# A change to a kernel

A Trainium2 kernel in raw Bass. Each change is traced through the code before it is run; then its result is given, and at the end why.

## The inputs

From the reference program:

~~~python
D_MODEL = 1024
BATCH = 1
SEQ = 256
DEPTH = 1
DA_GROUPS = ((128, 1), (512, 4), (2048, 16))
DA_HEADS = 4
DA_HEAD_DIM = 128
DA_WIDTH = DA_HEADS * DA_HEAD_DIM
DA_BLOCK = 128
GLA_HEADS = 4
GLA_KEY_DIM = D_MODEL // 2
GLA_VALUE_DIM = D_MODEL
GLA_DK = GLA_KEY_DIM // GLA_HEADS
GLA_DV = GLA_VALUE_DIM // GLA_HEADS
GLA_GATE_RANK = 16
GLA_GATE_NORMALIZER = 16.0
GLA_CHUNK = 64
N_EXPERTS = 32
TOP_K = 4
D_FF = D_MODEL
SWIGLU_ALPHA = 1.702
SWIGLU_LIMIT = 7.0
MOE_BLOCK = 128
RMS_EPS = 1e-5
NEG_INF = -1e30
IN_SPLITS = (3 * len(DA_GROUPS) * DA_WIDTH, GLA_KEY_DIM, GLA_KEY_DIM, GLA_VALUE_DIM,
             GLA_VALUE_DIM, GLA_GATE_RANK, 2 * D_MODEL)
IN_WIDTH = sum(IN_SPLITS)
IN_OFFSETS = tuple(sum(IN_SPLITS[:i + 1]) for i in range(len(IN_SPLITS) - 1))
kernel_name = "hybrid_dilated_gla_moe_block"
_drawn_inputs = setup_inputs
def setup_inputs(seed: int = 0) -> dict:
    key = jax.random.key(seed)
    ks = jax.random.split(key, 17)
    f32 = jnp.float32
    def nrm(k, shape, fan_in):
        return jax.random.normal(k, shape, f32) * (fan_in ** -0.5)
    def gain(k, shape):
        return 1.0 + 0.02 * jax.random.normal(k, shape, f32)
    def small(k, shape, scale):
        return scale * jax.random.normal(k, shape, f32)
    return {
        'x': jax.random.normal(ks[0], (BATCH, SEQ, D_MODEL), f32),
        'ln1_w': gain(ks[1], (DEPTH, D_MODEL)),
        'w_in': nrm(ks[2], (DEPTH, D_MODEL, IN_WIDTH), D_MODEL),
        'w_gk2': nrm(ks[3], (DEPTH, GLA_GATE_RANK, GLA_KEY_DIM), GLA_GATE_RANK),
        'b_gk2': small(ks[4], (DEPTH, GLA_KEY_DIM), 0.1),
        'gla_norm_w': gain(ks[5], (DEPTH, GLA_DV)),
        'w_proj_a': nrm(ks[6], (DEPTH, DA_WIDTH, D_MODEL), DA_WIDTH),
        'w_proj_b': nrm(ks[7], (DEPTH, GLA_VALUE_DIM, D_MODEL), GLA_VALUE_DIM),
        'w_out': nrm(ks[8], (DEPTH, D_MODEL, D_MODEL), D_MODEL),
        'ln2_w': gain(ks[9], (DEPTH, D_MODEL)),
        'w_router': nrm(ks[10], (DEPTH, D_MODEL, N_EXPERTS), D_MODEL),
        'b_router': small(ks[11], (DEPTH, N_EXPERTS), 0.01),
        'w_up': nrm(ks[12], (DEPTH, N_EXPERTS, D_MODEL, 2 * D_FF), D_MODEL),
        'b_up': small(ks[13], (DEPTH, N_EXPERTS, 2 * D_FF), 0.02),
        'w_down': nrm(ks[14], (DEPTH, N_EXPERTS, D_FF, D_MODEL), D_FF),
        'b_down': small(ks[15], (DEPTH, N_EXPERTS, D_MODEL), 0.02),
        'lnf_w': gain(ks[16], (D_MODEL,)),
    }
def setup_inputs(seed=0):
    import zlib
    import numpy as np
    out = dict(_drawn_inputs(seed))
    spreads = {}
    factors = {'b_up': 5.306, 'b_down': 6.133, 'lnf_w': 2.859}
    for name, (base, spread) in spreads.items():
        noise = np.random.default_rng([zlib.crc32(name.encode()), seed]).standard_normal(out[name].shape)
        drawn = base * np.exp(spread * noise) if base else spread * noise
        out[name] = __import__('jax').numpy.asarray(drawn.astype(out[name].dtype))
    for name, factor in factors.items():
        out[name] = (out[name] * factor).astype(out[name].dtype)
    return out
~~~

## The kernel

This version passes the check below. Parts that the changes do not touch are left out, as marked.

~~~python
from contextlib import ExitStack
import concourse.bass as bass
from concourse import mybir
ALU = mybir.AluOpType
ACT = mybir.ActivationFunctionType
AX_X = mybir.AxisListType.X
F32 = mybir.dt.float32
F32R = mybir.dt.float32r
BF16 = mybir.dt.bfloat16
I32 = mybir.dt.int32
P = 128
D = 1024
SEQ = 256
TT = SEQ // P
KT = D // P
GROUPS = ((128, 1), (512, 4), (2048, 16))
NG = len(GROUPS)
NH = 4
DK = 128
DV = 256
CH = 64
NCH = SEQ // CH
RANK = 16
GLR_PARTS = 4
E = 32
TOPK = 4
CAP = 64
# ... lines 28 to 34 left out
QKV_CHUNKS = 3 * NG
C_GQ, C_GK, C_GV, C_GOG, C_MERGE, C_PA, C_PB, C_WO, DENSE = 9, 10, 11, 13, 15, 19, 20, 22, 24
UNITS = 2 * DENSE
PROJ_UNITS = 2 * C_PA
U_PA, U_PB, U_WO = 2 * C_PA, 2 * C_PB, 2 * C_WO
# ... lines 40 to 42 left out
HP = P // 2
# ... lines 44 to 48 left out
SPLITS = 3
# ... lines 50 to 63 left out
S_GLR, S_Z, S_GL, S_GLA, S_OBT = 15, 25, 29, 30, 35
def layer(nc, x, ln1_w, w_in, w_gk2, b_gk2, gla_norm_w, w_proj_a, w_proj_b, w_out,
          ln2_w, w_router, b_router, w_up, b_up, w_down, b_down, lnf_w, out):
    ctx = ExitStack()
    with ctx:
        def sb(name, shape, dt=F32):
            return ctx.enter_context(nc.sbuf_tensor(name, shape, dt))
        def sem(name):
            return ctx.enter_context(nc.semaphore(name))
# ... lines 73 to 78 left out
        h_sb = sb("h_sb", [P, TT, D])
        xnT = sb("xnT", [P, KT, SEQ])
# ... lines 81 to 119 left out
        gk2_head = [arena[32 * h:32 * h + RANK, T0 + 3328:T0 + 3328 + DK] for h in range(NH)]
# ... lines 121 to 130 left out
        sel_g = at(M0 + 1920, 2 * TT * CAP).rearrange("p (t s) -> p t s", t=TT)
# ... lines 132 to 135 left out
        sel0 = sel_g[:, :, 0:CAP]
        selT = moe_r("selT", [P, 2, SEQ], 2 * SEQ)
# ... lines 138 to 141 left out
        gates = at(M0 + 1344, TT * NEXT).rearrange("p (t n) -> p t n", t=TT)
        selT_f = at(M0 + 1664, SEQ)
        shared = sb("shared", [P, 1088])
        masks = shared[:, 0:ROW_COLS // 2].bitcast(BF16)
        gla_w = shared[:, 576:576 + DV]
# ... lines 147 to 152 stand in the diff
        slot_no = sb("slot_no", [P, P])
        pick = sb("pick", [P, NEXT])
        vec_r = sb("vec_r", [KT + NH, P])
        vecT = sb("vecT", [P, 2 * KT + NH])
# ... lines 157 to 162 stand in the diff
        epsc = sb("epsc", [P, 1])
        ssq = sb("ssq", [P, 2])
        ssq4 = sb("ssq4", [P, TT, 3])
        warm = sb("warm", [P, 2])
        slot_no1 = sb("slot_no1", [P, CAP])
# ... lines 168 to 190 left out
        sel = sb("sel", [P, TT, CAP], BF16)
        g_slot = sb("g_slot", [P, 2])
        pickL = sb("pickL", [P, UNROLL, CAP], BF16)
        ones64 = sb("ones64", [P, CAP])
        banks = ctx.enter_context(nc.psum_tensor("ps", [P, 8, 512], F32))
        ps = [banks[:, i, :] for i in range(8)]
        slot_loaded = [sem(f"slot_loaded{i}") for i in range(RING)]
        chunk_in = [sem(f"chunk_in{i}") for i in range(PLACES)]
        chunk_used, half_used = sem("chunk_used"), sem("half_used")
        early_in = [sem(f"early_in{i}") for i in range(6)]
        ln2P_in, second_half_in = sem("ln2P_in"), sem("second_half_in")
        x_in = [sem(f"x_in{t}") for t in range(TT)]
        last_part_in, last_half_in, ln1_in, ln1_ps, xs_ok = (
            sem(n) for n in ("last_part_in", "last_half_in", "ln1_in", "ln1_ps", "xs_ok"))
        part_in = [sem(f"part_in{c}") for c in range(DENSE_RING + 3)] + [second_half_in]
        vec_in, glr_in, bias_in, router_in, glaw_in, lnf_in = (
            sem(n) for n in ("vec_in", "glr_in", "bias_in", "router_in", "glaw_in", "lnf_in"))
        ident_ok, dist_ok, const_ok, mask_ok = (sem(n) for n in ("ident_ok", "dist_ok", "const_ok", "mask_ok"))
        vecT_ps, vecT_ok = sem("vecT_ps"), sem("vecT_ok")
        early_ok, ssq_ok, sq1_ok, root_ok, rstd_ok, diag_ok, xT_ps = (
            sem(n) for n in ("early_ok", "ssq_ok", "sq1_ok", "root_ok", "rstd_ok", "diag_ok", "xT_ps"))
        w_part_ok = sem("w_part_ok")
        w_high_ok, w_low_ok, x_high_ok, x_low_ok = (
            sem(n) for n in ("w_high_ok", "w_low_ok", "x_high_ok", "x_low_ok"))
        proj_done, proj_out, tile_done = sem("proj_done"), sem("proj_out"), sem("tile_done")
        added = sem("added")
        oa_high_ok, oa_low_ok, ob_low_ok, mixed_low_ok = (
# ... lines 218 to 225 stand in the diff
            sem(n) for n in ("sig_ok", "o_ssq", "o_root", "o_norm", "obT_ps", "obT_ok"))
        h2_ok, h2_ssq, h2_root, h2_rstd, xs2_ok, x2T_ps, x2T_ok = (
            sem(n) for n in ("h2_ok", "h2_ssq", "h2_root", "h2_rstd", "xs2_ok",
                             "x2T_ps", "x2T_ok"))
        hi_ok, mid_ok = sem("hi_ok"), sem("mid_ok")
        low_ok = [sem(f"low_ok{t}") for t in range(TT)]
        res_ok = [sem(f"res_ok{t}") for t in range(TT)]
        wo_half, part_ok, sel0_ok, xin_half_ps, xin_half_ok = (
            sem(n) for n in ("wo_half", "part_ok", "sel0_ok", "xin_half_ps", "xin_half_ok"))
        lg_ps, lg_shift, lg_exp, taken_ok, count_ps, turns_ok = (
            sem(n) for n in ("lg_ps", "lg_shift", "lg_exp", "taken_ok", "count_ps", "turns_ok"))
        resets_ok, ssq4_ok = sem("resets_ok"), sem("ssq4_ok")
        sel_g_ok = sem("sel_g_ok")
        sel_ok, pick_ok, xin_ps, xin_ok, selT_ps, selT_out, selT_ok = (
            sem(n) for n in ("sel_ok", "pick_ok", "xin_ps", "xin_ok", "selT_ps", "selT_out", "selT_ok"))
        glu_ok, sig_done, act_ok, actT_ps, actT_ok = (
            sem(n) for n in ("glu_ok", "sig_done", "act_ok", "actT_ps", "actT_ok"))
        y_out, y_ok = sem("y_out"), sem("y_ok")
        last_root, stored = sem("last_root"), sem("stored")
        a_tile, mix_ok, mixT_ps, mix_high_ok = (sem(n) for n in ("a_tile", "mix_ok", "mixT_ps", "mix_high_ok"))
        last_rstd, out_ok = sem("last_rstd"), sem("out_ok")
        sum_ps, last_sq, scaled_ok, normed_ok = (
            sem(n) for n in ("sum_ps", "last_sq", "scaled_ok", "normed_ok"))
        SUM_BANK = (6, 7, 4, 5)
        dve_step, dve_turn, act_step = (sem(n) for n in ("dve_step", "dve_turn", "act_step"))
# ... lines 251 to 337 left out
        def glr_part(g):
            return glrT[0:RANK, :] if g == 0 else xnT[0:RANK, 2 + g, :]
        @block.sync
        def _(sp):
            for t in range(TT):
                sp.dma_start(h_sb[:, t, :], x[0, t * P:t * P + P, :]).then_inc(x_in[t], 16)
            def small_loads():
                sp.dma_start(vec_r[0:KT, :], ln2_w[0].rearrange("(k p) -> k p", p=P)).then_inc(vec_in, 16)
                sp.dma_start(vec_r[KT:KT + NH, :], b_gk2[0].rearrange("(k p) -> k p", p=P)).then_inc(vec_in, 16)
                sp.dma_start(glr_w[:, :, :],
                             w_in[0].rearrange("(k p) n -> p k n", p=P)[:, :, GLR_COL:GLR_COL + RANK]).then_inc(glr_in, 16)
                for h in range(NH):
                    sp.dma_start(gk2_head[h], w_gk2[0][:, h * DK:h * DK + DK]).then_inc(glr_in, 16)
                sp.dma_start(router_w[:, :, :], w_router[0].rearrange("(k p) n -> p k n", p=P)).then_inc(router_in, 16)
# ... lines 352 to 357 left out
            for c in range(DENSE):
                if c == DENSE_RING:
                    sp.dma_start(bias_f[:, 0:2 * D], b_up[0]).then_inc(bias_in, 16)
                    sp.dma_start(bias_f[:, 2 * D:3 * D], b_down[0]).then_inc(bias_in, 16)
# ... lines 362 to 393 left out
            for n in range(SPLITS):
# ... lines 395 to 398 left out
                sp.wait_ge(proj_done, UNITS - SPLITS + n + 1)
# ... lines 400 to 489 left out
            sp.dma_start(lnf, lnf_w.rearrange("(a n) -> a n", a=1).broadcast_to([P, D])).then_inc(lnf_in, 16)
# ... lines 491 to 496 left out
        def _(pool):
            pool.memset(ident[:, :], 0.0).then_inc(ident_ok, 1)
            pool.wait_ge(ident_ok, 1)
            pool.affine_select(out=ident[:, :], in_=ident[:, :], compare_op=ALU.not_equal, fill=1.0, base=0,
                               pattern=[[-1, P]], channel_multiplier=1).then_inc(ident_ok, 1)
            pool.iota(dist[:, 0:P], [[-1, P]], base=0, channel_multiplier=2).then_inc(dist_ok, 1)
            pool.iota(dist[:, P:384], [[-1, SEQ]], base=P, channel_multiplier=2).then_inc(dist_ok, 1)
            pool.iota(dist[:, 384:448], [[-2, HP]], base=0, channel_multiplier=2).then_inc(dist_ok, 1)
            pool.iota(dist[:, 448:576], [[-2, P]], base=P, channel_multiplier=2).then_inc(dist_ok, 1)
            pool.iota(pick_i, [[-1, NEXT]], base=2 * NEXT, channel_multiplier=1).then_inc(dist_ok, 1)
            pool.iota(slot_no[:, :], [[0, 2], [1, CAP]], base=0, channel_multiplier=0,
# ... lines 508 to 519 left out
            pool.iota(slot_no1[:, :], [[1, CAP]], base=1, channel_multiplier=0,
                      allow_small_or_imprecise_dtypes=True).then_inc(const_ok, 1)
            pool.wait_ge(const_ok, 9)
            for g in range(NG - 1):
                pool.memset(probT_far[HP:P, g, :, 0, :], 0.0).then_inc(mask_ok, 1)
            pool.wait_ge(dist_ok, 5)
            pool.tensor_scalar(dist[HP:P, 0:384], dist[HP:P, 0:384], 1 - P, None, ALU.add).then_inc(mask_ok, 1)
            pool.tensor_scalar(dist[HP:P, 384:576], dist[HP:P, 384:576], -P, None, ALU.add).then_inc(mask_ok, 1)
            pool.wait_ge(mask_ok, 4)
            centred = dmod[:, 0:384]
            pool.tensor_scalar(centred, dist[:, 0:384], -HP, None, ALU.add).then_inc(mask_ok, 1)
            pool.wait_ge(mask_ok, 5)
            pool.tensor_tensor(centred, centred, centred, ALU.mult).then_inc(mask_ok, 1)
            pool.wait_ge(mask_ok, 6)
            for cols, d in zip(NEAR_COLS, (slice(0, P), slice(P, 384))):
                pool.tensor_scalar(masks[:, cols], dmod[:, d], float(HP * HP), NEG, ALU.is_gt, ALU.mult).then_inc(mask_ok, 1)
            pool.wait_ge(dist_ok, 4 + NG)
            for g in range(1, NG):
# ... lines 538 to 551 stand in the diff
        def _(act):
            act.dma_start(ln1_r, ln1_w[0].rearrange("(k p) -> k p", p=P)).then_inc(ln1_in, 16)
            act.wait_ge(early_ok, 2)
            act.activation(warm[:, 0:1], epsc[:, 0:1], ACT.Sqrt)
            for t in range(TT):
                act.wait_ge(x_in[t], 16)
                act.activation(xs[:, t, SQ_COLS[t]:D], h_sb[:, t, SQ_COLS[t]:D], ACT.Square,
# ... lines 559 to 561 left out
                act.activation(rstd[:, t:t + 1], ssq[:, t:t + 1], ACT.Sqrt, bias=ssq4[:, t, 0:1], scale=1.0 / D)\
                   .then_inc(root_ok, 1)
            def w_high(u):
                c = u // 2
                if c < DENSE_RING:
                    act.wait_ge(slot_loaded[c] if u % 2 else part_in[c], 16)
                elif u % 2 == 0:
                    act.wait_ge(slot_loaded[c % DENSE_RING], 16 * (c // DENSE_RING + 1))
                if u >= SPLITS:
                    act.wait_ge(proj_done, u - SPLITS + 1)
                act.activation(split_w(u, 0), half_chunk(u), ACT.Copy).then_inc(w_high_ok, 1)
            act.wait_ge(part_in[0], 16)
            act.activation(split_w(0, 0)[:, 0:2, :], half_chunk(0)[:, 0:2, :], ACT.Copy).then_inc(w_part_ok, 1)
            act.wait_ge(lnf_in, 16)
            act.activation(split_w(0, 0)[:, 2:4, :], half_chunk(0)[:, 2:4, :], ACT.Copy).then_inc(w_high_ok, 1)
            act.wait_ge(rstd_ok, 2)
            for t in range(TT):
                act.activation(xs[:, t, 512:D], h_sb[:, t, 512:D], ACT.Copy, scale=rstd[:, t:t + 1]).then_inc(xs_ok, 1)
            act.wait_ge(x_high_ok, 2)
            for k in range(4, KT):
                act.wait_ge(xT_ps, k // 2 + 1)
                act.activation(x_split[:, 0, k, :], ps[2 + k // 2][:, k % 2 * SEQ:k % 2 * SEQ + SEQ], ACT.Copy,
# ... lines 584 to 586 left out
            def projection_out(u):
                c, s = u // 2, u % 2
                if c in NATURAL:
                    if s == 0:
                        return
                    for t in range(TT):
# ... lines 593 to 605 left out
                        act.activation(dst, ps[t][:, :], ACT.Copy).then_inc(proj_out, 1)
                    return
                if c == 0:
                    if s == 0:
                        return
                    for b in range(2):
# ... lines 612 to 615 left out
                        act.activation(qkT[:, c, 0, 2 * b:2 * b + 2, :], ps[b][:, :].rearrange("p (h t) -> p h t", h=2),
                                       ACT.Copy).then_inc(proj_out, 1)
# ... lines 618 to 629 left out
            def probT_out(h):
                act.wait_ge(at_pT_ps, h + 1)
                act.activation(probT_near, ps[6][:, 0:3 * P], ACT.Copy).then_inc(at_pT, 1)
                for g in range(NG - 1):
                    act.activation(probT_far[0:HP, g, :, 0, :],
                                   ps[6][g * HP:g * HP + HP, 3 * P:4 * P].rearrange("p (c j) -> p c j", c=2), ACT.Copy)\
                       .then_inc(at_pT, 1)
                act.activation(probT_far[:, :, :, 1, :], ps[7][:, 0:SEQ].rearrange("p (g c j) -> p g c j", g=NG - 1, c=2),
                               ACT.Copy).then_inc(at_pT, 1)
            def gate_log():
                act.wait_ge(gl_abs, 1)
                act.activation(t2, t2, ACT.Exp, scale=-1.0).then_inc(act_step, 1)
                act.wait_ge(act_step, 1)
                act.activation(t2, t2, ACT.Ln, bias=1.0).then_inc(gl_log, 1)
            def gate_exp():
                act.wait_ge(gl_cum, 1)
                act.activation(t2, t3, ACT.Exp, scale=1.0 / 16.0).then_inc(gl_e, 1)
                act.activation(t4, t3, ACT.Exp, scale=-1.0 / 16.0).then_inc(gl_e, 1)
                act.wait_ge(gl_diff, 1)
                act.activation(t1, t1, ACT.Exp, scale=1.0 / 16.0).then_inc(gl_e, 1)
            def cross_out():
                act.wait_ge(cross_ps, 1)
                act.activation(crossT, ps[6][:, :].rearrange("p (h t) -> p h t", h=NH), ACT.Copy).then_inc(cross_ok, 1)
            def o_evac(t):
# ... lines 654 to 656 left out
                for half in range(2):
                    act.activation(g_o[:, t, half * 512:half * 512 + 512], ps[O_BANK[t][half]][:, :], ACT.Copy)\
                       .then_inc(o_out, 1)
            for u in range(UNITS):
                if u < PROJ_UNITS:
                    projection_out(u)
# ... lines 663 to 670 stand in the diff
                if u >= S_ATT and u < S_ATT + 2 * NH:
                    h, odd = (u - S_ATT) // 2, (u - S_ATT) % 2
                    if odd:
                        probT_out(h)
                        if h + 1 < NH:
                            softmax_exp(h + 1)
# ... lines 677 to 689 stand in the diff
                    cross_out()
                if u == S_GLA:
                    act.wait_ge(proj_out, act_outs(2 * C_MERGE))
                    act.activation(g_o[:, :, :], gog[:, :, :], ACT.Sigmoid).then_inc(sig_ok, 1)
                if u == S_GLA + 1:
# ... lines 695 to 700 left out
                if u == S_OBT:
                    act.wait_ge(oa_low_ok, 1)
                    for j, bank in enumerate((3, 4, 5, 2)):
                        act.wait_ge(obT_ps, j + 1)
                        act.activation(ob_high[:, 2 * j:2 * j + 2, :],
                                       ps[bank][:, :].rearrange("p (k t) -> p k t", k=2), ACT.Copy).then_inc(obT_ok, 1)
                if u == S_OBT - 1:
                    act.wait_ge(o_norm, TT * NH)
                    act.activation(oa_split[:, 0, :, :], oaT[:, :, :], ACT.Copy).then_inc(oa_high_ok, 1)
            act.activation(warm[:, 0:1], epsc[:, 0:1], ACT.Sqrt)
            def squares(n):
                t, first, cols = SHARE[n]
# ... lines 713 to 720 stand in the diff
            squares(4)
            act.wait_ge(ssq4_ok, 5)
            act.wait_ge(part_ok, 1)
            act.activation(rstd[:, 1:2], ssq4[:, 1, 2:3], ACT.Sqrt, bias=ssq[:, 1:2], scale=1.0 / D).then_inc(h2_root, 1)
            for t in range(TT):
                act.wait_ge(h2_rstd, t + 1)
                act.activation(xs2[:, t, :].rearrange("q (c s p) -> q c s p", c=2, s=4),
                               h_sb[:, t, :].rearrange("q (c p s) -> q c s p", c=2, s=4), ACT.Copy,
                               scale=rstd[:, t:t + 1]).then_inc(xs2_ok, 1)
                act.wait_ge(xs2_ok, t + 1)
                act.activation(xs2p[:, 0, t, :], xs2[:, t, :], ACT.Copy).then_inc(hi_ok, 1)
# ... lines 732 to 734 left out
            for t in range(TT):
                act.wait_ge(res_ok[t], 1)
                act.activation(xs2p[:, 1, t, :], xs2[:, t, :], ACT.Copy).then_inc(mid_ok, 1)
            act.wait_ge(turns_ok, 1)
            last_turn = act.value_load(turns_i[0:1, 0:1], min_val=TURNS - 1, max_val=TURNS * MAX_ROUNDS - 1)
            def one_hot_out(n1, par, bank=0):
                act.wait_ge(selT_ps, n1)
                act.wait_ge(selT_ok, n1)
                act.activation(selT_f[:, :], ps[bank][:, 0:SEQ], ACT.Copy, accum_out=g_slot[:, par:par + 1])\
# ... lines 744 to 747 left out
            def expert_act(i, u):
# ... lines 749 to 751 left out
                act.activation(actT, ps[2][:, :], ACT.Copy).then_inc(actT_ok, 1)
# ... lines 753 to 767 left out
            act.activation(actT, ps[2][:, :], ACT.Copy).then_inc(actT_ok, 1)
# ... lines 769 to 771 left out
            act.activation(act_last, ps[2][:, :], ACT.Copy).then_inc(actT_ok, 1)
# ... lines 773 to 776 left out
            act.activation(y_split[:, 0, :], ps[3][:, :], ACT.Copy, scale=g_slot[:, 0:1]).then_inc(y_out, 1)
            act.wait_ge(chunk_used, last_turn * TURN_CHUNKS + down_end(UNROLL - 1, True))
            act.wait_ge(selT_out, n_last(4))
            act.activation(y_last[:, 0, :], ps[1][:, :], ACT.Copy, scale=g_slot[:, 1:2]).then_inc(y_out, 1)
# ... lines 781 to 794 left out
            act.activation(h_sb[:, 1, 512:D], h_sb[:, 1, 512:D], ACT.Copy, scale=rstd[:, 1:2]).then_inc(normed_ok, 1)
            act.wait_ge(normed_ok, 1)
            act.dma_start(out[0].rearrange("(t p) c -> p t c", p=P)[:, 1, 512:D], h_sb[:, 1, 512:D]).then_inc(stored, 16)
            act.wait_ge(stored, 16 * 4)
        @block.vector
        def _(dve):
            steps = [0]
# ... lines 802 to 804 left out
            def then(ins):
                steps[0] += 1
                ins.then_inc(dve_step, 1)
                dve.wait_ge(dve_step, steps[0])
            dve.memset(ones[:, :], 1.0).then_inc(early_ok, 1)
            dve.memset(epsc[:, :], EPS).then_inc(early_ok, 1)
            def x_inverse(t):
# ... lines 812 to 814 left out
                dve.tensor_scalar(diag[:, t, :], ident[:, :], rstd[:, t:t + 1], None, ALU.mult).then_inc(diag_ok, 1)
            def x_squares(t):
                dve.wait_ge(x_in[t], 16)
                dve.tensor_tensor_reduce(xs[:, t, 0:SQ_COLS[t]], h_sb[:, t, 0:SQ_COLS[t]], h_sb[:, t, 0:SQ_COLS[t]],
                                         1.0 / D, EPS, ALU.mult, ALU.add, ssq4[:, t, 0:1]).then_inc(ssq_ok, 1)
            x_squares(0)
            dve.wait_ge(ident_ok, 2)
# ... lines 822 to 873 left out
            def share_T(n):
                t, first, cols = SHARE[n]
                at_col = 256 if n == 4 else 0
                return t, first // P, cols // P, ps[B_BANK[min(n, 3)]][:, at_col:at_col + cols]
            def router_side(n):
                t, k, tiles, bank = share_T(n)
                dve.wait_ge(x2T_ps, n + 1)
                dve.tensor_tensor(xnT[:, k:k + tiles, t * P:t * P + P], bank.rearrange("p (k t) -> p k t", k=tiles),
                                  ln2T[:, k:k + tiles].unsqueeze(2).broadcast_to([P, tiles, P]), ALU.mult)\
                   .then_inc(x2T_ok, 1)
            def residual(n):
                t, first, cols = SHARE[n]
                if t == 0:
                    dve.wait_ge(tile_done, tiles_done(C_WO + n // 2))
                elif n == 3:
                    dve.wait_ge(wo_half, 1)
                else:
                    dve.wait_ge(proj_done, U_WO + 2 if n == 1 else UNITS)
                part = h_sb[:, t, first:first + cols]
                dve.tensor_tensor(part, ps[WO_BANK[n]][:, 0:cols], part, ALU.add)\
                   .then_inc(h2_ok, 1)
            def top_four(t):
                dve.wait_ge(lg_ps, t + 1)
                then(dve.scalar_tensor_tensor(out=logit(t), in0=ps[6][:, t * E:t * E + E],
                                              scalar=rstd[:, t:t + 1], in1=router_b[:, :],
                                              op0=ALU.mult, op1=ALU.add))
                then(dve.max(ranked[:, t, 0:8], logit(t)))
                fourth = ranked[:, t, TOPK - 1:TOPK]
                step(dve.scalar_tensor_tensor(out=tied[:, t, :], in0=ranked[:, t, :], scalar=fourth, in1=unit[:, :],
                                              op0=ALU.is_equal, op1=ALU.mult))
                step(dve.tensor_scalar(taken[:, t, :], logit(t), fourth, -1.0, ALU.is_ge, ALU.add))
                dve.wait_ge(dve_step, steps[0] - 1)
                step(dve.tensor_tensor_scan(n_tied[:, t, :], ones64[:, 0:8 + E], tied[:, t, :], 0.0, ALU.mult, ALU.add))
# ... lines 907 to 912 stand in the diff
                then(dve.tensor_tensor(chosen[:, t:t + 1], taken[:, t, 0:1], rstd[:, t:t + 1], ALU.mult))
            def first_slots(t):
                dve.wait_ge(count_ps, t + 1)
                dve.tensor_scalar(sel0[:, t, :], slot_no1[:, :], ps[3][:, t * E:t * E + 1], chosen[:, t:t + 1],
                                  ALU.is_equal, ALU.mult).then_inc(sel0_ok, 1)
# ... lines 918 to 926 left out
            def largest(h):
# ... lines 928 to 930 left out
                for t, cols in enumerate(TILE_COLS):
                    then(dve.tensor_tensor_reduce(prob[:, cols], ps[3 + t][:, 0:cols.stop - cols.start], masks[:, cols],
                                                  scale, -3.0e38, ALU.add, ALU.max, a_max[:, t:t + 1]))
# ... lines 934 to 939 left out
            def attention_out(h):
                dve.wait_ge(at_o_ps, h + 1)
                dve.tensor_copy(oaT[:, h, :].rearrange("p (t j c) -> p t j c", t=TT, c=2),
                                ps[2][:, 0:SEQ].rearrange("p (t c j) -> p t j c", t=TT, c=2)).then_inc(at_o, 1)
            def mix_low(j):
                for t in range(TT):
                    dve.wait_ge(mix_high_ok, TT * j + t + 1)
                    part = (slice(4 * j, 4 * j + 4), slice(t * P, t * P + P))
# ... lines 948 to 951 left out
            def gate_logits():
                dve.wait_ge(z_ps, 1)
# ... lines 954 to 956 left out
                dve.scalar_tensor_tensor(out=t2, in0=t1, scalar=-1.0, in1=t1, op0=ALU.mult, op1=ALU.max)\
                   .then_inc(gl_abs, 1)
            def gate_sums():
                dve.wait_ge(gl_log, 1)
                then(dve.scalar_tensor_tensor(out=t1, in0=t1, scalar=0.0, in1=t2, op0=ALU.min, op1=ALU.subtract))
                dve.wait_ge(resets_ok, 2)
                dve.tensor_tensor_scan(t3, resets, t1, 0.0, ALU.mult, ALU.add).then_inc(gl_cum, 1)
                dve.wait_ge(gl_cum, 1)
                cum = t3.rearrange("p (a c) -> p a c", c=CH)
                dve.tensor_tensor(t1.rearrange("p (a c) -> p a c", c=CH),
                                  cum[:, :, CH - 1:CH].broadcast_to([P, NH * NCH, CH]), cum, ALU.subtract)\
                   .then_inc(gl_diff, 1)
            def gate_products():
                dve.wait_ge(gl_e, 2)
# ... lines 971 to 976 left out
                dve.wait_ge(gl_e, 3)
                then(dve.tensor_tensor(gkT, gkT, t1, ALU.mult))
                for i, (edge, src) in enumerate(((k_edge, gkT), (q_edge, gqT))):
                    dve.tensor_tensor(edge.rearrange("p h (c s) -> p h c s", c=2),
                                      src.rearrange("p (h c s) -> p h c s", h=NH, c=NCH)[:, :, 2 * i:2 * i + 2, :],
                                      decay[:, i, :, :].unsqueeze(3).broadcast_to([P, NH, 2, CH]), ALU.mult)\
                       .then_inc(gl_ops, 1)
            def halves_added(u):
                c, s = u // 2, u % 2
                if c == 1:
                    if s:
                        for m in range(4):
# ... lines 989 to 992 left out
                            dve.tensor_reduce(qkT[:, 1, 0, m, :], ps[2 + m].rearrange("p (i t) -> p t i", i=2),
                                              AX_X, ALU.add).then_inc(added, 1)
                    return
                for m in range(2):
# ... lines 997 to 1006 left out
                    dve.tensor_reduce(dst, ps[m].rearrange("p (i t) -> p t i", i=2), AX_X, ALU.add).then_inc(added, 1)
            for u in range(UNITS):
                if by_weights(u):
                    halves_added(u)
                if U_PB <= u < U_WO and (u - U_PB) % 2:
                    j = (u - U_PB) // 2
                    for t in range(TT):
                        part = merge[:, 1, j, t, :]
# ... lines 1015 to 1019 left out
                        dve.tensor_tensor(part, merge[:, 0, j, t, :], part, ALU.add).then_inc(mix_ok, 1)
# ... lines 1021 to 1064 left out
                if u == S_GLA + 2:
                    dve.wait_ge(o_out, 4)
                    for t in range(TT):
                        for h in range(NH):
                            o = g_o[:, t, h * DV:h * DV + DV]
                            n = NH * t + h
                            squares = at(TMP0 + 2048 + n * DV, DV)
# ... lines 1072 to 1074 left out
                    dve.wait_ge(dve_step, steps[0])
                    dve.sem_inc(o_ssq, 1)
# ... lines 1077 to 1096 left out
                if U_PA <= u < U_PB:
                    dve.wait_ge(proj_out, act_outs(PROJ_UNITS))
                    for t in range(TT):
# ... lines 1100 to 1103 left out
                        part = merge[:, 0, u - U_PA, t, :]
                        then(dve.tensor_tensor(part, part, ps[A_BANK[2 * (u - U_PA) + t]][:, :], ALU.mult))
# ... lines 1106 to 1108 left out
            def gathered(par):
                dve.tensor_tensor(xin[:, par, :, :], ps[2][:, :].rearrange("p (k s) -> p k s", k=KT),
                                  ln2P[:, :].unsqueeze(2).broadcast_to([P, KT, CAP]), ALU.mult).then_inc(xin_ok, 1)
# ... lines 1112 to 1116 left out
            residual(0)
            residual(1)
            router_side(0)
            router_side(1)
            residual(2)
            router_side(2)
            dve.wait_ge(ssq4_ok, 3)
            dve.tensor_reduce(ssq[:, 0:1], ssq4[:, 0, 0:2], AX_X, ALU.add).then_inc(h2_ssq, 1)
            residual(3)
            inverse_root(0)
            router_side(3)
            dve.wait_ge(router_in, 32)
            dve.wait_ge(ssq4_ok, 4)
# ... lines 1130 to 1138 stand in the diff
            dve.tensor_tensor(gate[:, :, :], ranked[:, :, 8:8 + E], ranked[:, :, 0:1].broadcast_to([P, TT, E]),
                              ALU.subtract)\
               .then_inc(lg_shift, 1)
            then(dve.tensor_scalar(slots[:, :, 0:E], place1[:, :, :], -1.0, None, ALU.add))
            def choose_slots(n):
                for t in range(TT):
                    dve.tensor_scalar(sel[:, t, :], slot_no[:, 0:CAP], slots[:, t, bass.ds(n, 1)], None,
# ... lines 1146 to 1155 left out
            for half, ready in enumerate((xin_half_ps, xin_ps)):
                tiles, count = slice(half * 2, 2 + half * 6), 2 + half * 4
                dve.wait_ge(ready, 1)
                dve.tensor_tensor(xin[:, 0, tiles, :],
                                  ps[(4, 2)[half]][:, 0:count * CAP].rearrange("p (k s) -> p k s", k=count),
                                  ln2P0[:, tiles].unsqueeze(2).broadcast_to([P, count, CAP]), ALU.mult)\
# ... lines 1162 to 1184 left out
            dve.sem_inc(turns_ok, 1)
# ... lines 1186 to 1245 left out
            for q in (2, 3):
                cols = slice((q % 2) * 512, (q % 2) * 512 + 512)
                dve.wait_ge(sum_ps, q + 1)
                dve.tensor_tensor(h_sb[:, 1, cols], ps[SUM_BANK[q]][:, :], lnf[:, cols], ALU.mult).then_inc(scaled_ok, 1)
# ... lines 1250 to 1256 left out
            dve.tensor_scalar(h_sb[:, 1, 0:512], h_sb[:, 1, 0:512], rstd[:, 1:2], None, ALU.mult).then_inc(out_ok, 1)
        @block.tensor
        def _(pe):
            def mm(dst, lhsT, rhs, start, stop):
                return pe.matmul(dst, lhsT, rhs, start=start, stop=stop, skip_group_check=True)
# ... lines 1262 to 1266 left out
            pe.wait_ge(ident_ok, 2)
            pe.wait_ge(ln1_in, 16)
            pe.transpose(ps[6][:, 0:KT], ln1_r, ident[0:KT, 0:KT]).then_inc(ln1_ps, 1)
# ... lines 1270 to 1327 left out
            def projection(u):
# ... lines 1329 to 1342 left out
                if c in NATURAL:
                    first = u % 2 == 0
                    tokens = [slice(t, SEQ, 2) if c < QKV_CHUNKS and c > 2 else slice(t * P, t * P + P) for t in range(TT)]
# ... lines 1346 to 1356 left out
                for m in range(2):
                    bank_free(u, m)
                    for k in range(KT):
                        w = [split_w(u, i)[:, k, m * P:m * P + P] for i in range(2)]
                        mm(ps[m], w[0], x_both[:, k, :, :].rearrange("p i t -> p (i t)"), k == 0, False)
                        ins = mm(ps[m][:, 0:SEQ], w[1], x_split[:, 0, k, :], False, k == KT - 1)
# ... lines 1363 to 1388 left out
                ins.then_inc(proj_done, 1)
            def mix_transposed(j):
                pe.wait_ge(mix_ok, TT * j + TT)
                for t in range(TT):
                    for k in range(4):
# ... lines 1394 to 1412 stand in the diff
                    for g in range(NG):
                        cols = FAR_COLS[t][g - 1] if g else NEAR_COLS[t]
                        cols = slice(cols.start - TILE_COLS[t].start, cols.stop - TILE_COLS[t].start)
                        for c in range(2):
                            keys = qkT[:, 1, g, h, c:(t + 1) * P:2] if g else qkT[:, 1, g, h, 0:(t + 1) * P]
                            ins = mm(ps[3 + t][c * HP:c * HP + HP, cols], qkT[:, 0, g, h, t * P + c:t * P + P:2], keys,
                                     True, True)
                ins.then_inc(at_score, 1)
            def at_transposes(h):
                pe.wait_ge(at_prob, 2 * (h + 1))
                blocks = [NEAR_COLS[0], slice(256, 384), slice(384, 512), slice(128, 256), *FAR_COLS[1]]
                for n, cols in enumerate(blocks):
                    ins = pe.transpose(ps[6 + n // 4][:, n % 4 * P:n % 4 * P + P], prob[:, cols], ident[:, :])
                ins.then_inc(at_pT_ps, 1)
            def at_values(h):
# ... lines 1428 to 1433 left out
                cols = slice(h * DK, h * DK + DK)
                mm(ps[2][:, 0:SEQ], v_at[:, 0, 0, cols], probT_near[:, 0:SEQ], True, False)
                mm(ps[2][:, P:SEQ], v_at[:, 0, 1, cols], probT_near[:, SEQ:3 * P], False, False)
                out_T = ps[2][:, 0:SEQ].rearrange("p (t c j) -> p c t j", t=TT, c=2)
                for g in range(1, NG):
                    for c in range(2):
                        ins = mm(out_T[:, c, :, :], v_at[:, g, c, cols], probT_far[:, g - 1, c, :, :], False,
# ... lines 1441 to 1456 left out
            def gla_within(t, done):
                for h in range(NH):
                    ins = mm(o_bank(t, h), attT[:, NH * t + h, :], gv[:, t, h * DV:h * DV + DV], h % 2 == 0, done)
                return ins
            def gla_across():
                for h in range(NH):
                    ins = mm(o_bank(1, h), crossT[:, h, :], gv[:, 0, h * DV:h * DV + DV], False, True)
                ins.then_inc(o_ps, 1)
            first_projection()
            for u in range(PROJ_UNITS):
# ... lines 1467 to 1470 left out
                if u == 3:
                    pe.wait_ge(vec_in, 32)
                    nv = KT + NH
                    pe.transpose(ps[6][:, 0:nv], vec_r[:, :], ident[0:nv, 0:nv]).then_inc(vecT_ps, 1)
# ... lines 1475 to 1484 left out
                if u == S_GLR:
                    pe.wait_ge(glr_in, 16 + 16 * NH)
                    for k in range(0, KT, GLR_PARTS):
                        for i in (1, 0):
                            for g in range(GLR_PARTS):
                                last = k + GLR_PARTS == KT and i == 0
# ... lines 1491 to 1499 stand in the diff
                    ins.then_inc(z_ps, 1)
                if u == S_GL:
                    pe.wait_ge(gl_ops, 2)
                    for t in range(TT):
# ... lines 1504 to 1513 left out
                if u == S_OBT:
                    pe.wait_ge(o_norm, TT * NH)
                    for j, bank in enumerate((3, 4, 5, 2)):
                        for n in range(4):
                            k, t = 2 * j + n // 2, n % 2
                            ins = pe.transpose(ps[bank][:, n * P:n * P + P], g_o[:, t, k * P:k * P + P], ident[:, :])
                        ins.then_inc(obT_ps, 1)
            def h_transposed(n):
                pe.wait_ge(h2_ok, n + 1)
                t, first, cols = SHARE[n]
                at_col = 256 if n == 4 else 0
                for m in range(cols // P):
# ... lines 1526 to 1537 stand in the diff
                if u == U_PB + 2:
                    mix_transposed(0)
            def half_bank(bank, half):
                return ps[bank][half * CAP:half * CAP + CAP, :]
            def bias(bank, n, first):
                for half in range(2):
                    mm(half_bank(bank, half), pickL[:, n, :],
# ... lines 1545 to 1547 left out
            def up_bias(m):
                for bank, first in ((0, 0), (1, D)):
                    for half in range(2):
                        mm(half_bank(bank, half), pickL[:, m % UNROLL, :], hidden_half(bias_p[:, first:first + D], half),
                           True, False)
            def keep_warm(count):
                for _ in range(count):
                    mm(ps[0][:, :], ones[:, :], bias_p[:, 0:512], True, True)
            def first_gather(t, tiles):
# ... lines 1557 to 1564 stand in the diff
                if (u - U_WO) % 2:
                    ins.then_inc(tile_done, 1)
                if u == U_WO:
                    mix_transposed(1)
                if u < U_WO + 2:
                    mixers_out(u, 1).then_inc(proj_done, 1)
            mixers_out(UNITS - 2, 1, 0, 256)
            pe.wait_ge(h2_ok, 2)
            mixers_out(UNITS - 2, 1, 256, 256).then_inc(proj_done, 1)
            h_transposed(0)
# ... lines 1575 to 1591 stand in the diff
            first_gather(0, range(0, 6))
            pe.wait_ge(pick_ok, 2)
            bias(FIRST_BANK[0], 0, 0)
            bias(FIRST_BANK[1], 0, D)
            pe.wait_ge(taken_ok, 2)
            mm(ps[3][:, E:2 * E], upto[:, :], taken_b[:, 1, :], True, False)
            mm(ps[3][:, E:2 * E], ones[:, :], taken_b[:, 0, :], False, True).then_inc(count_ps, 1)
# ... lines 1599 to 1602 left out
            def gather():
                for k in range(KT):
                    for n in range(PIECES * TT):
                        ins = mm(ps[2][:, k * CAP:k * CAP + CAP], xs2p[:, n // TT, n % TT, k * P:k * P + P],
                                 sel[:, n % TT, :], n == 0, n == PIECES * TT - 1)
                ins.then_inc(xin_ps, 1)
            def one_hot_transposed(n_gated, bank=0):
                pe.wait_ge(sel_g_ok, n_gated)
                for t in range(TT):
                    ins = pe.transpose(ps[bank][:, t * P:t * P + P], sel_g[:, t, :], ident[:, :])
                ins.then_inc(selT_ps, 1)
            def scatter(par, t, piece, first=False):
                for half in range(2):
                    rows = slice(half * CAP, half * CAP + CAP)
                    mm(ps[SUM_BANK[2 * t + half]][:, :], selT[rows, par, t * P:t * P + P], y_split[rows, piece, :],
# ... lines 1618 to 1825 left out
~~~

## The check

Each version is built for the chip and then run in the instruction-level simulator with its race detector on. The run must end, and the outputs must be finite and agree with the reference within bounds. A version can fail by a data race, a semaphore race, a deadlock, NaN or inf, wrong values, a read of memory that it has not written, or a refusal by the build. The simulator fills memory that was never written with NaN and refuses most reads of bytes that still belong to an earlier tile. The race detector takes semaphore waits and drains, with what follows from them, as order. Queue order serves between TensorE's matmuls and transposes, except in the row-tile case below; on another engine it does not order a compute instruction's write after an earlier compute instruction's read, whatever the distance. It also counts as data races, when nothing orders them, two engines on one PSUM bank and 32-partition quadrant, reads included; two matmuls from different row tiles of one tiling mode into one bank and quadrant; and two Pool instructions in which different Q7 cores both read or both write the same 16 partitions, the cores being counted from each operand's start partition. A wait on an engine's compute instruction covers its earlier compute instructions. Most reads of SBUF or PSUM bytes last written under another tensor's name are refused, padding included.

## Change 1, to the kernel above

~~~diff
--- before.py
+++ after.py
@@ -147,6 +147,7 @@
         causal = shared[:, 832:832 + P].bitcast(I32)
         glr_w = shared[:, 960:960 + P].rearrange("p (k r) -> p k r", k=KT)
         lnf = shared[:, 0:D]
+        fold = shared[:, D:D + E]
         ident = sb("ident", [P, P])
         upto = sb("upto", [P, P], BF16)
         ones = sb("ones", [P, P], BF16)
@@ -157,6 +158,7 @@
         ln2P = sb("ln2P", [P, KT])
         ln2P0 = sb("ln2P0", [P, KT])
         glrT = sb("glrT", [P, SEQ])
+        lg_part = glrT[:, :]
         router_w = sb("router_w", [P, KT, E])
         router_b = sb("router_b", [P, E])
         bias_p = sb("bias_p", [P, 3 * D], BF16)
@@ -218,8 +220,8 @@
             sem(n) for n in ("oa_high_ok", "oa_low_ok", "ob_low_ok", "mixed_low_ok"))
         at_score, at_max, at_exp, at_prob, at_pT_ps, at_pT, at_o_ps, at_o = (
             sem(n) for n in ("at_score", "at_max", "at_exp", "at_prob", "at_pT_ps", "at_pT", "at_o_ps", "at_o"))
-        glr_ps, glr_ok, z_ps, gl_abs, gl_log, gl_cum, gl_e, gl_diff, gl_ops = (
-            sem(n) for n in ("glr_ps", "glr_ok", "z_ps", "gl_abs", "gl_log", "gl_cum", "gl_e", "gl_diff", "gl_ops"))
+        groups_ps, groups_ok, z_ps, gl_abs, gl_log, gl_cum, gl_e, gl_diff, gl_ops = (
+            sem(n) for n in ("groups_ps", "groups_ok", "z_ps", "gl_abs", "gl_log", "gl_cum", "gl_e", "gl_diff", "gl_ops"))
         att_zero, att_ps, cross_ps, att_ok, cross_ok, o_ps, o_out = (
             sem(n) for n in ("att_zero", "att_ps", "cross_ps", "att_ok", "cross_ok", "o_ps", "o_out"))
         sig_ok, o_ssq, o_root, o_norm, obT_ps, obT_ok = (
@@ -538,14 +540,18 @@
                 for t, d in enumerate((slice(0, HP), slice(HP, 192))):
                     pool.tensor_scalar(masks[:, FAR_COLS[t][g - 1]], left_over[g - 1][:, d], 0.0, NEG, ALU.is_gt, ALU.mult)                        .then_inc(mask_ok, 1)
             for g in range(1, GLR_PARTS):
-                pool.wait_ge(glr_ok, GLR_PARTS + g - 1)
-                pool.tensor_tensor(glr_part(0), glr_part(0), glr_part(g), ALU.add).then_inc(glr_ok, 1)
+                pool.wait_ge(groups_ok, GLR_PARTS + g - 1)
+                pool.tensor_tensor(glr_part(0), glr_part(0), glr_part(g), ALU.add).then_inc(groups_ok, 1)
             pool.wait_ge(at_o, NH)
             pool.memset(resets, 1.0).then_inc(resets_ok, 1)
             pool.wait_ge(resets_ok, 1)
             pool.memset(resets.rearrange("p (a c) -> p a c", c=CH)[:, :, 0:1], 0.0).then_inc(resets_ok, 1)
             pool.wait_ge(z_ps, 1)
             pool.memset(attT[:, :, :], 0.0).then_inc(att_zero, 1)
+            pool.tensor_tensor(fold, ident[:, 0:E], ident[:, E:2 * E], ALU.add).then_inc(ident_ok, 1)
+            for g in range(2, P // E):
+                pool.wait_ge(ident_ok, g + 1)
+                pool.tensor_tensor(fold, fold, ident[:, g * E:g * E + E], ALU.add).then_inc(ident_ok, 1)
             pool.wait_ge(proj_done, U_PB)
             pool.memset(selT[:, 1, :].bitcast(F32), 0.0).then_inc(selT_ok, 1)
         @block.scalar
@@ -663,8 +669,9 @@
                 if u == U_WO:
                     mix_high(1)
                 if u == S_Z + 2:
+                    w_high(u + SPLITS - 1)
                     gate_exp()
-                if u + SPLITS < UNITS:
+                if u != S_Z + 1 and u + SPLITS < UNITS:
                     w_high(u + SPLITS)
                 if u == U_PB + 2:
                     mix_high(0)
@@ -677,13 +684,13 @@
                     elif h == 0:
                         softmax_exp(0)
                 if u == S_GLR:
-                    act.wait_ge(glr_ps, GLR_PARTS)
+                    act.wait_ge(groups_ps, GLR_PARTS)
                     for g in range(GLR_PARTS):
-                        act.activation(glr_part(g), ps[5][32 * g:32 * g + RANK, 0:SEQ], ACT.Copy).then_inc(glr_ok, 1)
+                        act.activation(glr_part(g), ps[5][32 * g:32 * g + RANK, 0:SEQ], ACT.Copy).then_inc(groups_ok, 1)
                 if u == S_Z - 3:
-                    act.wait_ge(glr_ok, 2 * GLR_PARTS - 1)
+                    act.wait_ge(groups_ok, 2 * GLR_PARTS - 1)
                     for h in range(1, NH):
-                        act.activation(glrT[32 * h:32 * h + RANK, :], glr_part(0), ACT.Copy).then_inc(glr_ok, 1)
+                        act.activation(glrT[32 * h:32 * h + RANK, :], glr_part(0), ACT.Copy).then_inc(groups_ok, 1)
                 if u == S_Z:
                     gate_log()
                 if u == S_GL:
@@ -713,8 +720,11 @@
                 act.wait_ge(h2_ok, n + 1)
                 act.activation(at(TMP0 + t * D + first, cols), h_sb[:, t, first:first + cols], ACT.Square,
                                accum_out=ssq4[:, t, n // 2:n // 2 + 1]).then_inc(ssq4_ok, 1)
-            for n in range(3):
-                squares(n)
+            squares(0)
+            squares(1)
+            act.wait_ge(groups_ps, GLR_PARTS + P // E)
+            act.activation(lg_part, ps[2][:, 0:SEQ], ACT.Copy).then_inc(groups_ok, 1)
+            squares(2)
             act.wait_ge(h2_ssq, 1)
             act.activation(rstd[:, 0:1], ssq[:, 0:1], ACT.Sqrt, bias=epsc[:, 0:1], scale=1.0 / D).then_inc(h2_root, 1)
             squares(3)
@@ -907,6 +917,8 @@
                 dve.wait_ge(dve_step, steps[0] - 1)
                 then(dve.scalar_tensor_tensor(out=taken[:, t, :], in0=logit(t), scalar=fourth, in1=taken[:, t, :],
                                               op0=ALU.is_gt, op1=ALU.add))
+                if t == 0:
+                    residual(4)
                 dve.tensor_tensor(taken_b[:, t, :], n_tied[:, t, 8:8 + E], taken[:, t, :], ALU.is_le)\
                    .then_inc(taken_ok, 1)
                 then(dve.tensor_tensor(taken[:, t, :], n_tied[:, t, 8:8 + E], taken[:, t, :], ALU.is_le))
@@ -1130,9 +1142,8 @@
             then(dve.tensor_reduce(ssq[:, 1:2], ssq4[:, 1, 0:2], AX_X, ALU.add))
             dve.tensor_scalar(ssq[:, 1:2], ssq[:, 1:2], 1.0 / D, EPS, ALU.mult, ALU.add).then_inc(part_ok, 1)
             top_four(0)
-            residual(4)
+            router_side(4)
             first_slots(0)
-            router_side(4)
             inverse_root(1)
             top_four(1)
             first_slots(1)
@@ -1394,19 +1405,19 @@
                         ins = pe.transpose(ps[MIX_BANK[j][t]][:, k * P:k * P + P], merge[:, 1, j, t, k * P:k * P + P],
                                            ident[:, :])
                     ins.then_inc(mixT_ps, 1)
-            def mixers_out(u, t, first=0, cols=512):
+            def mixers_out(u, t, first=0, cols=512, steps=range(4)):
                 pe.wait_ge(w_low_ok, u + 1)
                 n = u - U_WO
                 pe.wait_ge(mixed_low_ok, 2 if n % 2 == 0 else 3 + t)
                 bank = ps[WO_BANK[n // 2 * 2 + t + (first > 0)]]
-                for k in range(4):
+                for k in steps:
                     kk = 4 * (n % 2) + k
                     ins = product(bank[:, 0:cols], [part[:, kk, t * P:t * P + P] for part in (mixed_high, mixed_low)],
                                   [split_w(u, i)[:, k, first:first + cols] for i in range(2)], kk == 0, kk == KT - 1)
                 return ins
             def at_scores(h):
                 if h == 0:
-                    pe.wait_ge(glr_ok, GLR_PARTS)
+                    pe.wait_ge(groups_ok, GLR_PARTS)
                     pe.wait_ge(proj_out, act_outs(2 * QKV_CHUNKS - 2))
                     pe.wait_ge(added, dve_outs(2 * QKV_CHUNKS))
                 for t in range(TT):
@@ -1491,9 +1502,9 @@
                                 ins = mm(ps[5][32 * g:32 * g + RANK, 0:SEQ], glr_w[:, k + g, :],
                                          x_split[:, i, k + g, :].bitcast(F32), k == 0 and i == 1, last)
                                 if last:
-                                    ins.then_inc(glr_ps, 1)
+                                    ins.then_inc(groups_ps, 1)
                 if u == S_Z:
-                    pe.wait_ge(glr_ok, 2 * GLR_PARTS + NH - 2)
+                    pe.wait_ge(groups_ok, 2 * GLR_PARTS + NH - 2)
                     pe.wait_ge(glr_in, 16 + 16 * NH)
                     for h in range(NH):
                         ins = mm(ps[3 + h][:, 0:SEQ], gk2_head[h], glrT[32 * h:32 * h + RANK, :], True, True)
@@ -1526,12 +1537,23 @@
                     ins = pe.transpose(ps[B_BANK[min(n, 3)]][:, at_col + m * P:at_col + m * P + P],
                                        h_sb[:, t, first + m * P:first + m * P + P], ident[:, :])
                 ins.then_inc(x2T_ps, 1)
+            def logits_by_groups():
+                pe.wait_ge(x2T_ok, 2)
+                for k in range(P // E):
+                    mm(ps[2][k * E:k * E + E, 0:SEQ], router_w[:, k, :], xnT[:, k, :], True, True)\
+                      .then_inc(groups_ps, 1)
+            def groups_folded():
+                pe.wait_ge(ident_ok, 1 + P // E)
+                pe.wait_ge(groups_ok, 2 * GLR_PARTS + NH - 1)
+                for t in range(TT):
+                    mm(ps[6][:, t * E:t * E + E], lg_part[:, t * P:t * P + P], fold, t == 0, False)
             def logits(n):
                 pe.wait_ge(x2T_ok, n + 1)
                 t, first, cols = SHARE[n]
                 for k in range(first // P, (first + cols) // P):
-                    ins = mm(ps[6][:, t * E:t * E + E], xnT[:, k, t * P:t * P + P], router_w[:, k, :],
-                             k == 0 and t == 0, k == KT - 1)
+                    for part in (slice(0, HP), slice(HP, P)):
+                        tokens = slice(t * P + part.start, t * P + part.stop)
+                        ins = mm(ps[6][part, t * E:t * E + E], xnT[:, k, tokens], router_w[:, k, :], False, k == KT - 1)
                 return ins
             for u in range(U_PA, U_WO):
                 (branch_a if u < U_PB else branch_b)(u)
@@ -1557,8 +1579,10 @@
                 for k in tiles:
                     first = (k // 2) * 2 * P + k % 2
                     at_col = (k if k < 2 else k - 2) * CAP
-                    ins = mm(ps[4 if k < 2 else 2][:, at_col:at_col + CAP], h_sb[:, t, first:first + 2 * P - 1:2],
-                             sel0[:, t, :], t == 0 and k in (0, 2), t == 1)
+                    for half in range(2):
+                        begin = first + half * P
+                        ins = mm(ps[4 if k < 2 else 2][half * HP:half * HP + HP, at_col:at_col + CAP],
+                                 h_sb[:, t, begin:begin + P - 1:2], sel0[:, t, :], t == 0 and k in (0, 2), t == 1)
                 return ins
             for u in range(U_WO, UNITS - 1):
                 ins = mixers_out(u, 0)
@@ -1575,17 +1599,18 @@
             h_transposed(1)
             mixers_out(UNITS - 1, 0).then_inc(tile_done, 1)
             pe.wait_ge(router_in, 32)
-            logits(0)
+            logits_by_groups()
+            mixers_out(UNITS - 1, 1, 0, 256, range(1))
             h_transposed(2)
-            mixers_out(UNITS - 1, 1, 0, 256).then_inc(wo_half, 1)
-            logits(1)
+            mixers_out(UNITS - 1, 1, 0, 256, range(1, 4)).then_inc(wo_half, 1)
+            groups_folded()
             h_transposed(3)
             logits(2).then_inc(lg_ps, 1)
             mixers_out(UNITS - 1, 1, 256, 256).then_inc(proj_done, 1)
+            logits(3)
+            h_transposed(4)
             pe.wait_ge(taken_ok, 1)
             mm(ps[3][:, 0:E], upto[:, :], taken_b[:, 0, :], True, True).then_inc(count_ps, 1)
-            logits(3)
-            h_transposed(4)
             keep_warm(2)
             logits(4).then_inc(lg_ps, 1)
             pe.wait_ge(sel0_ok, 1)
~~~

### Trace

1. The hunks in order.
 - `fold` names `shared[:, 1024:1056]`; `lg_part` names all of `glrT`.
 - `glr_ps`/`glr_ok` become `groups_ps`/`groups_ok`.
 - Pool builds `fold` from `ident`, with three more increments of `ident_ok`.
 - ACT moves `w_high(29)` from u = 26 to u = 27, ahead of `gate_exp()`.
 - ACT copies `ps[2][:, 0:SEQ]` to `lg_part` between `squares(1)` and `squares(2)`.
 - DVE: `residual(4)` moves inside `top_four(0)`, and `router_side(4)` moves before `first_slots(0)`.
 - `mixers_out` gains `steps`.
 - PE: `logits_by_groups` writes bank 2, `groups_folded` writes bank 6, and `logits` is split into two column halves.
 - `first_gather` is split into halves of 64 output partitions.
 - PE's tail order changes: `logits(3)` and `h_transposed(4)` now come before `pe.wait_ge(taken_ok, 1)`.

2. `fold` bytes. `shared` is 1088 wide; `glr_w` is 960:1088, so `fold` overlays it under the same tensor name. The last printed reads of `glr_w` are PE's at u = 15. Pool writes after `pool.wait_ge(z_ps, 1)`, incremented by PE at u = 25, and a wait on an engine's compute instruction covers its earlier compute instructions. The `lnf` DMA covers 0:1024 only. The overlay closes.

3. Does Pool read `ident` safely? On `ident_ok` Pool itself waited only for 1, yet `affine_select` gives 2. PE waits `ident_ok` 2 near its start, and Pool then waits for PE's `z_ps`, so the order follows through PE. The counts: g = 1 makes 3; g = 2 waits 3 and makes 4; g = 3 waits 4 and makes 5. PE's wait is 1 + 128/32 = 5. Closed.

4. Counts of the renamed semaphores. `groups_ps`: 4 at S_GLR, then 4, making 8; ACT waits 4 + 4. `groups_ok`: ACT 4, Pool 3, ACT 3, making 10; the copy makes 11; PE waits 8 + 4 - 1 = 11, and at S_Z it waits 10. They agree.

5. `lg_part` bytes. ACT overwrites `glrT` after `groups_ps` 8, later on PE than the u = 25 reads of `glrT`. All 128 partitions are written by the copy, since bank 2 gets partitions 32k to 32k+31 for k = 0..3. PE reads after `groups_ok` 11. Each of the four matmuls starts its own 32-partition quadrant, so no clearing reaches another group. The operands are fp32 and N is 256, inside one bank. Whether `B_BANK` or `WO_BANK` holds 2 is in left-out lines. `first_gather` reuses bank 2 only after PE's wait for 11, which covers ACT's read.

6. The value of the fold. `lg_part[32k+e, token]` holds the partial logit of depth tile k, and `fold[p, e]` is 1 where p mod 32 = e. The matmul sums k = 0..3. With t = 0, start clears the bank's bits; t = 1 writes other columns with clear bits and overwrites. `logits(2)`, (3) and (4) then add with start False, each to 64-partition halves, covering tokens 0 to 127. The sums are right.

7. The `w_high` shift. At u = 26 nothing is issued; at u = 27 `w_high(29)` runs, then `gate_exp()`, then `w_high(30)`. `w_high(29)` waits `proj_done` 27, which needs units 0 to 26 only. It does not stand behind the gate waits. No cycle shows in the printed lines.

8. `first_gather`: for first = 0 the halves begin at 0 and 128, each taking 64 columns with step 2 (0..126, 128..254), the same columns as before. Start is set in each half, clearing only that half's quadrants. `mixers_out` with `range(1)` and then `range(1, 4)` covers kk = 4, then 5..7, into the same bank. Closed.

9. Can the tail hang? DVE's `residual(4)` waits `proj_done` UNITS, from PE's `mixers_out(UNITS - 1, 1, 256, 256)`. PE issues that after `logits(2)`, with no wait for `taken_ok` in front. `h_transposed(4)` waits `h2_ok` 5, which `residual(4)` supplies. Then `taken_ok` follows. No cycle.

10. Bank 6 in the new tail. PE's order is `logits(2).then_inc(lg_ps, 1)`, the last `mixers_out`, `logits(3)`, `h_transposed(4)`, `pe.wait_ge(taken_ok, 1)`. DVE's `top_four(0)` does `dve.wait_ge(lg_ps, 1)` and reads `in0=ps[6][:, t * E:t * E + E]`, columns 0:32 of bank 6 on all 128 partitions. `logits(3)` writes `ps[6][part, 32:64]` for t = 1, in the same bank and all four quadrants. The question is what holds `logits(3)` until that DVE read has finished.

11. The waits between. `logits(3)` has `pe.wait_ge(x2T_ok, 4)`. The fourth increment is DVE's `router_side(3)`, which DVE issues before `part_ok` and before `top_four(0)`; it says nothing about the later read. The `mixers_out` before it waits `w_low_ok` and `mixed_low_ok`, both about operands of the last unit, already met by the preceding `mixers_out` call of that unit and t. `h_transposed(3)` waits `h2_ok` 4, from `residual(3)`, earlier still. Neither `residual(4)` (`h2_ok` 5) nor `taken_ok` 1 is awaited until after `logits(3)`.

12. In the earlier order, `logits(3)` stood behind `taken_ok` 1, an increment after the DVE read, so the read was covered; `logits(0)`, (1) and (2) all preceded `lg_ps`. That wait now comes two calls too late. The Trainium skill's PSUM page states that TensorE writing and VectorE reading one bank and quadrant collide even at disjoint columns, and that guarding must go by bank and quadrant. Columns 32:64 against 0:32 therefore give no cover.

13. The other moved items. `h_transposed(4)` shares a bank with share 3, but waits `h2_ok` 5, after `router_side(3)` read that bank. `logits(4)` waits `x2T_ok` 5, after `top_four(0)`. These are ordered.

14. Weighing. The counts, operands and values close, and no hang appears. What remains is PE's `logits(3)` writing bank 6 with no order against DVE's read of bank 6 in `top_four(0)`. The detector goes by ordering from waits, so it should report this whatever the timing. The forecast is a data race in the form of a PSUM bank conflict.

Verdict before the run: it fails with a data race (chance of passing: 5 in 100).

### Result

The version failed with a data race.

~~~text
PsumBankConflict: PSUM bank conflict (core 0): DVE READ(ps) and the earlier PE WRITE(ps) both use PSUM bank 6, partitions 0-31, and nothing orders them: the earlier instruction is PE instruction #1615 and engine DVE is only synchronized with PE instructions through #1600.
Prior Instruction I-3870 :  PE Matmult out=[dt.float32@ps_set+3104:[[4096, 64], [1, 32]]] in=[dt.float32@router_w_set+160:[[256, 128], [1, 32]], dt.float32@xnT_set+1408:[[2048, 128], [1, 64]]] start_tensor_calc=False stop_tensor_calc=False tile_size=(128, 64) tile_position=(0, 0) 
Current Instruction I-1519 : DVE TensorScalarPtr wait:S[lg_ps]>=1 out=[dt.float32@ranked_set+8:[[80, 128], [1, 32]]] in=[dt.float32@ps_set+3072:[[4096, 128], [1, 32]], dt.float32@rstd_set:[[2, 128], [1, 1]], dt.float32@router_b_set:[[32, 128], [1, 32]]] op0=AluOpType.mult reverse0=False op1=AluOpType.add reverse1=False apply_transpose=False is_tensor_scalar_addr=False is_scalar_tensor_tensor=True is_tensor_tensor_scan=False negate_second_output=False  update:S[dve_step]++1
~~~

## Trying a fix

Steps 10 to 12 found it: PE #1615, the `logits(3)` write at `ps_set+3104`, is unordered against DVE's `top_four(0)` read at +3072 in bank 6. `logits(3)` needs a later DVE event; `h_transposed(4)` already awaits `h2_ok` 5 from `residual(4)`, issued after that read.

~~~diff
--- before.py
+++ after.py
@@ -1608,6 +1608,6 @@
             logits(2).then_inc(lg_ps, 1)
             mixers_out(UNITS - 1, 1, 256, 256).then_inc(proj_done, 1)
+            h_transposed(4)
             logits(3)
-            h_transposed(4)
             pe.wait_ge(taken_ok, 1)
             mm(ps[3][:, 0:E], upto[:, :], taken_b[:, 0, :], True, True).then_inc(count_ps, 1)
~~~

The `h2_ok` 5 wait in `h_transposed(4)` now stands before `logits(3)` and covers DVE's earlier bank 6 read. `residual(4)` needs only `proj_done` UNITS, which PE has already issued, so no cycle arises, and no count changes. `logits(4)` still comes after `logits(3)`. The remaining risk is a conflict further on that this one hid, since `B_BANK`, `WO_BANK` and some waits stand in left-out lines; that risk looks modest. Chance of passing: 85 in 100.

The patched version passed the check.

The patched version passed, which bears out the cause; it was not run on a chip. The swap cures the fault with a wait already present. It orders a little more than the read needs: `logits(3)` now stands behind `residual(4)`, several DVE instructions after the read. `h_transposed(4)` stays ahead of the `taken_ok` wait. Another place would be a semaphore raised right after the read and awaited before `logits(3)`.

## Why change 1 failed

The deciding rule, in the check and in the Trainium skill's PSUM page, goes by bank and quadrant, not address. Before the change `pe.wait_ge(taken_ok, 1)`, met only after the read, stood in front of `logits(3)`. The PSUM page says such an overlap raises `PSUM_COLLISION` and mostly gives the reader wrong data, so a chip would be exposed whenever the two overlap; not run.

The trace in hindsight. The forecast was right, and steps 10 to 12 decided it.

One detail of step 6 is wrong without touching its conclusion: of the three later calls only `logits(2)` covers tokens 0 to 127, while `logits(3)` and `logits(4)`, with t = 1, cover tokens 128 to 255, as `xnT_set+1408` (5·256 + 128) in the message shows for `logits(3)`.

Step 5 left `B_BANK` and `WO_BANK` to left-out lines. The patched version keeps the bank 2 matmuls and copy and passes, which settles that doubt for the check, along with the `fold` overlay, the `groups_ok` and `ident_ok` counts and the absence of a hang.

To carry over. When a PSUM access is moved ahead of a semaphore wait, ask which earlier accesses, reads or writes, by another engine to the same PSUM bank and quadrant that wait was covering, even at disjoint columns.
